# A change to a kernel

A Trainium2 kernel in raw Bass. Each change is traced through the code before it is run; then its result is given, and at the end why.

## The inputs

From the reference program:

~~~python
D_MODEL = 1024
BATCH = 1
SEQ = 256
DEPTH = 2
N_MIXERS = 2
N_MLA = (DEPTH + 1) // 2
N_SSM = DEPTH // 2
MLA_HEADS = 8
QK_NOPE = 128
QK_ROPE = 64
V_DIM = 128
Q_LORA = 256
KV_LORA = 128
ROPE_THETA = 10000.0
Q_BLOCK = 128
SSM_WIDTH = D_MODEL
GROUP_CH = 16
N_GROUPS = SSM_WIDTH // GROUP_CH
STATE = 64
DT_MIN = 0.001
DT_MAX = 0.1
D_FF = 4 * D_MODEL
ALPHA = (2 * DEPTH) ** 0.25
BETA = (8 * DEPTH) ** -0.25
LN_EPS = 1e-5
RMS_EPS = 1e-6
N_A_LAYERS = DEPTH // 2
N_B_LAYERS = DEPTH - N_A_LAYERS
D_FF_2 = 2816
MACARON_WEIGHT = 0.5
D_RNN = D_MODEL
LRU_HEADS = 4
LRU_BLOCK = D_RNN // LRU_HEADS
CONV_WIDTH = 4
LRU_C = 8.0
N_HEADS = 8
HEAD_DIM = D_MODEL // N_HEADS
MOBA_BLOCK = 256
MOBA_TOPK = 3
Q_CHUNK = 16
N_BUCKETS = 32
MAX_DISTANCE = 128
_drawn_inputs = setup_inputs
def setup_inputs(seed=0):
    out = dict(first_inputs(seed))
    for name, value in second_inputs(seed + 1).items():
        if name != "x":
            out[name + "_2"] = value
    return out
def setup_inputs(seed=0):
    import zlib
    import numpy as np
    out = dict(_drawn_inputs(seed))
    spreads = {}
    factors = {'mla_q_norm': 8.0,
     'mla_kv_norm': 8.0,
     'ssm_log_dt': 44.224,
     'ssm_a_re': 64.0,
     'ssm_a_im': 38.08,
     'ssm_b_re': 53.776,
     'ssm_b_im': 53.936,
     'ssm_c_re': 54.44,
     'ssm_c_im': 53.16,
     'ssm_b_glu': 60.66,
     'mlp_b1': 4.431,
     'mod_mix_b': 5.391,
     'mod_ffn_b': 3.03,
     'lru_b_r_2': 8.0,
     'lru_b_i_2': 8.0,
     'ffn2_post_g_2': 2.678}
    for name, (base, spread) in spreads.items():
        noise = np.random.default_rng([zlib.crc32(name.encode()), seed]).standard_normal(out[name].shape)
        drawn = base * np.exp(spread * noise) if base else spread * noise
        out[name] = __import__('jax').numpy.asarray(drawn.astype(out[name].dtype))
    for name, factor in factors.items():
        out[name] = (out[name] * factor).astype(out[name].dtype)
    return out
~~~

## The kernel

This version passes the check below. Parts that the changes do not touch are left out, as marked.

~~~python
from contextlib import ExitStack
import math
import numpy as np
import concourse.bass as bass
from concourse import mybir
F32 = mybir.dt.float32
F32R = mybir.dt.float32r
I32 = mybir.dt.int32
ALU = mybir.AluOpType
ACT = mybir.ActivationFunctionType
P = 128
L = 256
T = L // P
D = 1024
KT = D // P
# ... lines 16 to 25 left out
PAIRS = 32
DUOS = PAIRS // 2
CONV = 4
SBUF_END = 229344
# ... lines 30 to 35 left out
class Steps:
    def __init__(self, eng, sem):
        self.eng, self.sem, self.n = eng, sem, 0
    def did(self, ins):
        self.n += 1
        return ins.then_inc(self.sem, 1)
    def settle(self):
        self.eng.wait_ge(self.sem, self.n)
PHASES = [("mla", 9), ("mlp0", 32), ("s5", 12), ("mlp1", 32), ("ffn10", 33), ("lru", 14), ("ffn20", 33),
          ("kv", 8), ("ffn11", 33), ("att", 8), ("ffn21", 33)]
FIRST = {}
_n = 0
for _name, _k in PHASES:
    FIRST[_name] = _n
# ... lines 50 to 72 left out
        out.extend((c, tt) for c in range(a, b) for tt in range(T))
# ... lines 74 to 99 left out
def passed(c, tt=1):
    return PASS_AT[(c, tt)]
# ... lines 102 to 112 left out
ROW_COUNT = {n: sum(1 for m, s in ROWS[:i + 1] if s == ROWS[i][1]) for i, (n, _) in enumerate(ROWS)}
ROW_INDEX = {n: i for i, (n, _) in enumerate(ROWS)}
BIASED = ["mlp0", "mlp1", "lru"]
# ... lines 116 to 122 stand in the diff
def piece_signal(n):
    return STAGE[n], 16 * len([k for k in range(n + 1) if STAGE[k] == STAGE[n]])
LN_GLUES = ["mla", "mlp0", "s5", "mlp1"]
RMS_GLUES = ["ffn10", "lru", "ffn20", "ffn11", "att", "ffn21"]
X_NORMS = ["mlp1", "ffn10", "lru", "ffn20", "ffn11", "att"]
AFTER_RMS = ["ffn10", "lru", "ffn20", "kv", "ffn11", "att", "ffn21"]
TOK2 = ["lru", "kv", "att"]
def build_program(nc, t, out):
    phases = [n for n, _ in PHASES]
    ctx = ExitStack()
    with ctx:
        def sb(name, shape, dt=F32):
            return ctx.enter_context(nc.sbuf_tensor(name, shape, dt))
        def sem(name):
            return ctx.enter_context(nc.semaphore(name))
        at = -(-(SBUF_END - nc.sbuf_bytes_remaining) // 32) * 32
        operands = sb("operands", [P, 4 * KT * L])
        xhi, xlo, hhi, hlo = (nc.alloc_sbuf_tensor_at(n, [P, KT, L], F32R, offset=at + 4 * KT * L * k)
                              for k, n in enumerate(("xhi", "xlo", "hhi", "hlo")))
        at = -(-(SBUF_END - nc.sbuf_bytes_remaining) // 32) * 32
# ... lines 143 to 145 left out
        X = sb("X", [P, T, D])
        work = sb("work", [P, 8960])
        Y = work[:, 0:2048].rearrange("p (t d) -> p t d", t=T)
        H = work[:, 2048:4096].rearrange("p (t d) -> p t d", t=T)
        TMP = work[:, 4096:6144]
        AR = work[:, 6144:8960]
        mod = sb("mod", [P, 7168])
# ... lines 153 to 163 stand in the diff
        mask = sb("mask", [P, L])
        small = sb("small", [P, 512])
        rope = sb("rope", [P, 2, T, 32])
        ps = ctx.enter_context(nc.psum_tensor("ps", [P, 8, 512], F32))
# ... lines 168 to 170 left out
        bias_store = nc.dram_tensor("bias_store", (HEADS, P * 386), F32, kind="Internal").ap()
        used = [0]
        def col(n):
            used[0] += n
            assert used[0] < 512
            return small[:, used[0] - n:used[0]]
        craw, csil = col(8), col(8)
        stats, mv, nmr = col(24), col(4), col(2)
        ssq, rsq, root, val = col(8), col(8), col(8), col(8)
        eps_ln, eps_rms, eps_rms4 = col(1), col(1), col(1)
        newton, recip = col(2), col(2)
# ... lines 182 to 190 stand in the diff
        lo_done = sem("lo_done")
# ... lines 192 to 200 stand in the diff
        row_used = sem("row_used")
        glue_done = sem("glue_done")
# ... lines 203 to 218 left out
        s5t_ok, s5p_ps, s5p_act, s5p_pool, s5p_dve = sem("s5t_ok"), sem("s5p_ps"), sem("s5p_act"), sem("s5p_pool"), sem("s5p_dve")
# ... lines 220 to 248 left out
        b_in = mod[:, 0:1024].rearrange("p (r q c) -> p r q c", r=2, q=PAIRS)
        b_dg = mod[:, 1024:3072].rearrange("p (m r i c) -> p m r i c", m=KT, r=2, i=4)
        c_pad = mod[:, 3072:5120].rearrange("p (m r n) -> p m r n", m=KT, r=2)
        s5_stage = mod[:, 5120:7168].rearrange("p (m r n) -> p m r n", m=KT, r=2)
# ... lines 253 to 261 stand in the diff
        bl_dg = mod[:, 3072:5120].rearrange("p (m r i c) -> p m r i c", m=KT, r=2, i=4)
        bl_stage = mod[:, 0:2048].rearrange("p (m r n) -> p m r n", m=KT, r=2)
        c_lag = mod[:, 3072:5120].rearrange("p (m r n) -> p m r n", m=KT, r=2)
# ... lines 265 to 355 left out
        mod_b = [t["mod_mix_b"][0], t["mod_ffn_b"][0], t["mod_mix_b"][1], t["mod_ffn_b"][1]]
# ... lines 357 to 366 left out
        def third_tile(f):
            m, q = THIRDS[f]
            return (B[:, :], A[:, :], G[:, m % 2, :])[q]
        def fetch(eng, n):
            m, q = THIRDS[n // 4]
            last = stage_use(n)
            if last is not None:
                eng.wait_ge(piece_used, last + 1)
            src = mod_w[m].rearrange("(k p) n -> p k n", p=P)[:, 2 * (n % 4):2 * (n % 4) + 2, D * q:D * (q + 1)]
            eng.dma_start(stage[STAGE[n]], src).then_inc(piece_in[piece_signal(n)[0]], 16)
# ... lines 377 to 385 left out
        def _(sp):
            def line(c):
                if c >= RAW:
                    sp.wait_ge(pe_pass, passed(c - RAW))
                src, shape = chunks[c]
                sp.dma_start(shaped(raw[:, c % RAW, :], shape), src).then_inc(raw_in[c % RAW], 16)
# ... lines 392 to 398 left out
            def cols(dst, src, s):
                with nc.allow_non_contiguous_dma(reason="short vectors"):
                    sp.dma_start(dst, src.rearrange("(k p) -> p k", p=P)).then_inc(s, 16)
# ... lines 402 to 405 left out
            def rows_between(name, k):
# ... lines 407 to 410 left out
                if name == "mlp1" and k == 0:
                    sp.wait_ge(x_used, DUOS)
                    bias_row("mlp1")
                if name == "mlp0" and k == 20:
                    sp.wait_ge(res_ok, 2)
                    load_row("lg2")
                    load_row("lb2")
                if name == "s5" and k == 8:
                    sp.wait_ge(res_ok, 4)
                    load_row("lg3")
                    load_row("lb3")
                if name == "mlp1" and k == 20:
                    sp.wait_ge(res_ok, 6)
                    load_row("pre_ffn10")
                    load_row("post_ffn10")
                    sp.wait_ge(glue_done, 4)
# ... lines 427 to 429 left out
                if name == "ffn10" and k == 20:
                    bias_row("lru")
                    sp.wait_ge(glue_done, 5)
# ... lines 433 to 439 left out
                        reload_row(r)
                if name == "att" and k == 4:
# ... lines 442 to 458 stand in the diff
                    sp.dma_start(X[:, :, :], t["x"][0].rearrange("(t p) d -> p t d", p=P)).then_inc(x_in, 16)
            line(1)
# ... lines 461 to 490 stand in the diff
                sp.dma_start(out[0, tt * P:(tt + 1) * P, :], X[:, tt, :]).then_inc(out_done, 16)
            sp.wait_ge(out_done, 32)
        @block.tensor
        def _(pe):
# ... lines 495 to 502 left out
            def columns(c, bank):
# ... lines 504 to 509 left out
                last.then_inc(pe_pass, 1)
            def project(name, c, bank, tt, h):
# ... lines 512 to 518 left out
                last.then_inc(pe_pass, 1)
# ... lines 520 to 544 left out
            def turn(name, tt):
# ... lines 546 to 553 left out
                src = Y if name in AFTER_RMS else H
# ... lines 555 to 606 left out
            def token_turn(name, i, tt):
                pe.wait_ge(tok_ok, TOK0[name] + 2 * i + tt + 1)
                src = TMP[:, 512 * (2 * i + tt):512 * (2 * i + tt + 1)] if name == "s5" else tok2[:, tt, :] if name in TOK2 else TMP[:, 512 * tt:512 * (tt + 1)]
# ... lines 610 to 689 left out
            def mla():
# ... lines 691 to 893 left out
            def lru():
# ... lines 895 to 932 left out
                pe.wait_ge(lg_ok, KT)
# ... lines 934 to 948 left out
            def att():
# ... lines 950 to 958 left out
                attention(1, qT2, kT2, V2, False)
                for tt in range(T):
# ... lines 961 to 987 stand in the diff
                cross(name, nxt)
        @block.scalar
        def _(act):
            steps = Steps(act, act_step)
            def hi(c):
# ... lines 993 to 995 left out
                if c >= SPL:
                    act.wait_ge(pe_pass, passed(c - SPL))
                n = width[c]
                act.activation(whi[:, c % SPL, 0:n], raw[:, c % RAW, 0:n], ACT.Copy).then_inc(hi_done, 1)
            def x_hi(name, tt):
                for hf in range(2):
                    act.wait_ge(xt_ps, 4 * XTS[name] + 2 * tt + hf + 1)
                    act.activation(xhi[:, 4 * hf:4 * hf + 4, cols_of(tt)],
                                   ps[:, x_bank(tt, hf), :].rearrange("p (k n) -> p k n", k=4), ACT.Copy).then_inc(xhi_ok, 1)
            def despread(f):
                for n in range(2):
                    act.wait_ge(modb_ps, 2 * f + n + 1)
                    act.activation(third_tile(f)[:, 512 * n:512 * (n + 1)], ps[:, third_banks[f][n], :], ACT.Copy,
                                   bias=1.0 if THIRDS[f][1] else 0.0).then_inc(modb_out, 1)
# ... lines 1010 to 1013 left out
            def warm_sqrt():
                steps.did(act.activation(root[:, 6:7], eps_ln, ACT.Sqrt))
                steps.settle()
# ... lines 1017 to 1058 left out
            def token_copy(name, i, tt, c, scale=None):
                act.wait_ge(pe_pass, passed(c, tt))
                bank = 4 + 2 * (i % 2) + tt
                if name == "s5":
                    dst = TMP[:, 512 * (2 * i + tt):512 * (2 * i + tt + 1)]
                else:
                    dst = tok2[:, tt, :] if name in TOK2 else TMP[:, 512 * tt:512 * (tt + 1)]
                if scale is None:
                    act.activation(dst, ps[:, bank, :], ACT.Copy).then_inc(tok_ok, 1)
                else:
                    act.activation(dst, ps[:, bank, :], ACT.Copy, scale=scale).then_inc(tok_ok, 1)
            def feature_copy(name, i, tt, dst):
# ... lines 1071 to 1077 left out
                act.activation(dst[:, 4 * i:4 * i + 4, cols_of(tt)], ps[:, 4 + 2 * (i % 2) + tt, :].rearrange("p (k n) -> p k n", k=4),
                               ACT.Copy).then_inc(feat_ok, 1)
            def x_scale(name, tt):
                act.wait_ge(x_rsq, 2 * X_NORMS.index(name) + tt + 1)
                return rsq[:, 2 + tt:3 + tt]
# ... lines 1083 to 1089 stand in the diff
                        act.wait_ge(hid_ok, h + 2 * (i - 1) + tt + 1)
                    r = TMP[:, 1024 + 512 * tt:1536 + 512 * tt]
# ... lines 1092 to 1157 left out
            def rope_table():
# ... lines 1159 to 1166 left out
                act.activation(rope[:, 0, :, :], hh, ACT.Copy, scale=-2.0, bias=1.0).then_inc(rope_tab, 1)
            def s5_matrix(q, bank):
                act.wait_ge(s5p_ps, q + 2)
# ... lines 1170 to 1173 left out
                src = ps[:, bank, :].rearrange("p (m r n) -> p m r n", m=2, r=2)
                act.activation(st[:, :, 0, :], src[:, :, 0, :], ACT.Copy)
                act.activation(st[:, :, 1, :], src[:, :, 1, :], ACT.Copy, scale=-1.0 if q < 4 else 1.0).then_inc(s5t_ok, 1)
# ... lines 1177 to 1180 left out
            def same_step():
                act.wait_ge(s5g_ps, 1)
                act.wait_ge(s5p_pool, 6)
                for b in range(2):
                    for i in range(4):
                        a = 32 * i
                        last = act.activation(s5G[a:a + 32, 4 * b:4 * b + 4, a:a + 32],
                                              ps[a:a + 32, 6 + b, :].rearrange("p (m n) -> p m n", m=4)[:, :, a:a + 32], ACT.Copy)
# ... lines 1189 to 1194 stand in the diff
                    steps.did(act.activation(qpT[:, 2 + tt, 0:KVL], ps[:, 4 + tt, QL:QL + KVL], ACT.Square, accum_out=ssq[:, 2 * tt + 1:2 * tt + 2]))
                    steps.settle()
# ... lines 1197 to 1203 left out
                act.activation(kpT, ps[:, 0, L:2 * L], ACT.Copy).then_inc(zhi_ok, 1)
                act.activation(xhi[:, 0:2, :].rearrange("p k l -> p (k l)"), ps[:, 7, :], ACT.Copy).then_inc(zhi_ok, 1)
                for b in range(4):
                    act.wait_ge(k_ps, b + 1)
                    act.activation(kT[:, 2 * b:2 * b + 2, :].rearrange("p h l -> p (h l)"), ps[:, b, :], ACT.Copy).then_inc(k_ok, 1)
                hi(4)
                for g in range(2):
                    for b in range(2):
                        act.wait_ge(q_ps, 2 * g + b + 1)
                        act.activation(qT[:, 4 * g + 2 * b:4 * g + 2 * b + 2, :].rearrange("p h l -> p (h l)"), ps[:, 4 * g + b, :], ACT.Copy).then_inc(q_ok, 1)
                for g in range(2):
                    act.wait_ge(qt_ps, g + 1)
                    act.activation(qpT[:, 2 * g:2 * g + 2, :].rearrange("p r l -> p (r l)"), ps[:, 4 * g + 3, :], ACT.Copy).then_inc(qt_ok, 1)
# ... lines 1217 to 1308 left out
            def lru():
# ... lines 1310 to 1315 left out
                def features(i):
                    for tt in range(T):
                        act.wait_ge(turn_ps, TURN0["lru"] + 2 * i + tt + 1)
                        for j in range(4):
                            m = 4 * i + j
                            src = ps[:, 4 + 2 * (i % 2) + tt, j * P:(j + 1) * P]
# ... lines 1322 to 1381 left out
            def softplus():
# ... lines 1383 to 1385 left out
                act.activation(lam_p, lam_p, ACT.Ln, bias=1.0).then_inc(lam_exp, 1)
# ... lines 1387 to 1401 left out
            def att():
# ... lines 1403 to 1412 left out
                hi(c + 6)
                for tt in range(T):
# ... lines 1415 to 1420 stand in the diff
            act.wait_ge(csil_ok, 1)
            for k in range(KT):
                last = act.activation(csB[:, k, :], ones[:, :], ACT.Copy, scale=csil[:, k:k + 1])
            last.then_inc(csb_ok, 1)
# ... lines 1425 to 1440 stand in the diff
            act.wait_ge(s5p_act, 1)
            act.activation(g0v[:, 2, :], g0v[:, 2, :], ACT.Exp).then_inc(s5p_act, 1)
            hi(0)
            act.wait_ge(s5p_pool, S5P_ANGLE)
            act.activation(rho, g0v[:, 3, :], ACT.Exp).then_inc(s5p_act, 1)
            act.activation(g0v[:, 6, :], g0v[:, 5, :], ACT.Sin)
            act.activation(g0v[:, 7, :], g0v[:, 5, :], ACT.Sin, scale=0.5).then_inc(s5p_act, 1)
            act.wait_ge(s5p_act, 4)
            act.activation(g0v[:, 7, :], g0v[:, 7, :], ACT.Square).then_inc(s5p_act, 1)
            act.wait_ge(s5p_act, 5)
            act.activation(g0v[:, 7, :], g0v[:, 7, :], ACT.Copy, scale=-2.0, bias=1.0).then_inc(s5p_act, 1)
# ... lines 1452 to 1466 left out
        def _(dve):
            steps = Steps(dve, dve_step)
            spare = small[0:1, 511:512]
            def do(ins):
                steps.did(ins)
                steps.settle()
            def lo(c):
                if c >= TOTAL:
                    return
                dve.wait_ge(hi_done, c + 1)
                n = width[c]
                dve.tensor_tensor(wlo[:, c % RAW, 0:n], raw[:, c % RAW, 0:n], whi[:, c % SPL, 0:n].bitcast(F32),
                                  ALU.subtract).then_inc(lo_done, 1)
# ... lines 1480 to 1494 left out
            def x_lo(name, tt):
                for hf in range(2):
                    dve.wait_ge(xhi_ok, 4 * XTS[name] + 2 * tt + hf + 1)
                    rest(xlo[:, 4 * hf:4 * hf + 4, cols_of(tt)], ps[:, x_bank(tt, hf), :].rearrange("p (k n) -> p k n", k=4),
                         xhi[:, 4 * hf:4 * hf + 4, cols_of(tt)]).then_inc(xt_ok, 1)
# ... lines 1500 to 1517 left out
            def ln_glue(name, tt):
# ... lines 1519 to 1540 left out
                dst, s = (H, h_ready) if k < 4 else (X, x_half)
                for hf in range(2):
                    c = slice(512 * hf, 512 * (hf + 1))
                    dve.scalar_tensor_tensor(dst[:, tt, c], H[:, tt, c], rsq[:, tt:tt + 1], B[:, c], ALU.mult, ALU.add).then_inc(s, 1)
# ... lines 1545 to 1547 left out
                if tt:
                    if k < 4:
                        dve.wait_ge(h_ready, 4 * XTS[nxt] + 4)
                    dve.memset(spare, 0.0).then_inc(glue_done, 1)
                    dve.wait_ge(glue_done, k + 1)
            def vectors(k):
# ... lines 1554 to 1558 left out
                do(dve.tensor_tensor(A[:, :], A[:, :], GA[:, :], ALU.mult))
            def residual(k):
                for tt in range(T):
# ... lines 1562 to 1571 stand in the diff
                dve.scalar_tensor_tensor(acc, w[:, 1, :], csil[:, 2 * kk + 1:2 * kk + 2], acc, ALU.mult, ALU.add).then_inc(piece_used, 1)
                dve.wait_ge(piece_used, n + 1)
            def rms_glue(name, nxt, tt):
                post, n = "post_" + name, RMS_GLUES.index(name)
                w = 4.0 if name in FFNS else 1.0
                dve.wait_ge(pe_pass, passed(last_chunk(name), tt))
                if tt == 0:
                    row_wait(dve, post)
                dve.tensor_tensor(Y[:, tt, 512:], ps[:, 2 * tt + 1, :], row(post)[:, 512:], ALU.mult).then_inc(acc_half, 1)
                dve.wait_ge(acc_ssq, 4 * n + 2 * tt + 1)
                dve.tensor_tensor(Y[:, tt, 0:512], ps[:, 2 * tt, :], row(post)[:, 0:512], ALU.mult).then_inc(acc_free, 1)
# ... lines 1583 to 1586 left out
                for hf in range(2):
                    c = slice(512 * hf, 512 * (hf + 1))
                    dve.scalar_tensor_tensor(X[:, tt, c], Y[:, tt, c], rsq[:, tt:tt + 1], X[:, tt, c], ALU.mult, ALU.add).then_inc(
# ... lines 1590 to 1706 left out
                return last
            def mla():
# ... lines 1709 to 1715 stand in the diff
                    dve.scalar_tensor_tensor(zn[:, tt, QL:QL + KVL], ps[:, zb, QL:QL + KVL], rsq[:, 2 * tt + 1:2 * tt + 2],
                                             G[:, 1, QL:QL + KVL], ALU.mult, ALU.mult)
# ... lines 1718 to 1726 left out
                output_lag()
                lo(4)
# ... lines 1729 to 1738 stand in the diff
                        if tt == 0:
# ... lines 1740 to 1750 stand in the diff
                wide = lambda k: g0v[:, k, :].rearrange("p (m i o) -> p m i o", i=4, o=1).to_broadcast([P, KT, 4, 32])
                quads = lambda x: x.rearrange("p m (i c) -> p m i c", i=4)
# ... lines 1753 to 1758 left out
                do(dve.tensor_tensor(o_re, o_re, tmp, ALU.add))
                do(dve.tensor_tensor(tmp, re, wide(10), ALU.mult))
# ... lines 1761 to 1767 stand in the diff
                dve.wait_ge(lam_exp, 1)
                do(dve.tensor_scalar(lam_n, lru_lam, -1.0, 0.0, ALU.mult, ALU.max))
                do(dve.tensor_tensor(lam_n, lam_n, lam_p, ALU.add))
                do(dve.tensor_scalar(lam_p, lam_n, 8.0, None, ALU.mult))
                do(dve.tensor_scalar(lam_n, lam_n, -8.0, None, ALU.mult))
            def attention(n):
# ... lines 1774 to 1777 left out
                for i in range(HEADS + 3):
# ... lines 1779 to 1791 left out
                    if 1 <= i <= HEADS:
                        h, e = i - 1, HEADS * n + i - 1
                        s = h % 3
                        dve.wait_ge(exp_ok, e + 1)
                        do(dve.reciprocal(newton[:, 0:2], atts[:, 2 * s:2 * s + 2]))
# ... lines 1797 to 1811 stand in the diff
                def both(ap):
                    return ap.rearrange("p (q o k) -> p q o k", q=2, o=1).to_broadcast([P, 2, 2, P])
# ... lines 1814 to 1817 left out
                def out_tile(m):
                    dve.wait_ge(x_used, 2 * m + 2)
                    dve.scalar_tensor_tensor(yT[:, m, :], uT[:, m, :], dskip[:, m:m + 1], ps[:, 2 + m % 2, 0:L], ALU.mult, ALU.add).then_inc(y_ok, 1)
# ... lines 1821 to 1886 left out
            def lru():
# ... lines 1888 to 1901 left out
                hf = lambda ap, q: ap[:, 4 * q:4 * q + 4, :]
# ... lines 1903 to 1961 left out
            def att():
                c = FIRST["att"]
                for j in range(3, 7):
                    lo(c + j)
# ... lines 1966 to 1972 stand in the diff
                steps.did(dve.tensor_scalar(ang[:, 32 * tt:32 * tt + 32], invf, posf[:, tt:tt + 1], None, ALU.mult))
            steps.settle()
            do(dve.tensor_scalar(turns, ang, 1 / TWO_PI, MAGIC, ALU.mult, ALU.add))
            do(dve.tensor_scalar(turns, turns, -MAGIC, None, ALU.add))
            do(dve.scalar_tensor_tensor(red, turns, -PI_A, ang, ALU.mult, ALU.add))
# ... lines 1978 to 1988 stand in the diff
                    do(dve.scalar_tensor_tensor(H[:, tt, c], ps[:, 2 + hf, :], 1.0, X[:, tt, c], ALU.add, ALU.mult))
                    dve.tensor_tensor(H[:, tt, c], H[:, tt, c], ps[:, hf, :], ALU.add).then_inc(h_ready, 1)
# ... lines 1991 to 1999 stand in the diff
                if name in run:
                    run[name]()
# ... lines 2002 to 2005 left out
        def _(pool):
            steps = Steps(pool, pool_step)
            TT, TS = pool.tensor_tensor, pool.tensor_scalar
# ... lines 2009 to 2018 stand in the diff
                return lambda dst: TT(dst, tmp, y, op)
            steps.did(pool.memset(ones[:, :], 1.0))
            for e, value in ((eps_ln, 1e-5), (eps_rms, 1e-6), (eps_rms4, 4e-6)):
# ... lines 2022 to 2035 stand in the diff
                             ldt_rows.rearrange("q (g o) -> q g o", o=1).to_broadcast([PAIRS, 2, 64])).then_inc(s5p_pool, 1)
# ... lines 2037 to 2047 left out
            TS(v(5), v(5), 3.1415925, -3.1415925, ALU.min, ALU.max).then_inc(s5p_pool, 1)
            pool.wait_ge(s5p_pool, S5P_ANGLE)
# ... lines 2050 to 2056 left out
            pool.wait_ge(s5p_dve, 1)
# ... lines 2058 to 2119 left out
            def relative_bias():
# ... lines 2121 to 2132 left out
                pool.dma_start(bias_store[:, 0:P * 385].rearrange("h (q m) -> h q m", m=385)[:, :, 0:384],
                               vrev_store.rearrange("h (o m) -> h o m", o=1).to_broadcast([HEADS, P, 384])).then_inc(bias_stored, 16)
                pool.wait_ge(bias_stored, 16)
            def load_bias():
                pool.wait_ge(hg_lo, 2)
                src = bias_store[:, P - 1:P - 1 + P * 384].rearrange("h (q m) -> q h m", m=384)[:, :, 0:L]
# ... lines 2139 to 2144 stand in the diff
            open_third(3)
            fetch(pool, 15)
            pool.wait_ge(glue_done, 2)
# ... lines 2148 to 2151 left out
            pool.wait_ge(piece_used, 28)
            for j in range(2):
                pool.dma_start(mod[:, 2048 * j:2048 * (j + 1)], s5_store[2 + j]).then_inc(s5_loaded, 16)
            pool.wait_ge(pe_pass, passed(last_chunk("mlp0")))
            for j in range(2):
                pool.dma_start(operands[:, 4096 + 2048 * j:4096 + 2048 * (j + 1)], s5_store[j]).then_inc(s5_loaded, 16)
            pool.wait_ge(glue_done, 3)
# ... lines 2159 to 2179 left out
~~~

## The check

Each version is built for the chip and then run in the instruction-level simulator with its race detector on. The run must end, and the outputs must be finite and agree with the reference within bounds. A version can fail by a data race, a semaphore race, a deadlock, NaN or inf, wrong values, a read of memory that it has not written, or a refusal by the build. The simulator fills memory that was never written with NaN and refuses most reads of bytes that still belong to an earlier tile. The race detector takes semaphore waits and drains, with what follows from them, as order. Queue order serves between TensorE's matmuls and transposes, except in the row-tile case below; on another engine it does not order a compute instruction's write after an earlier compute instruction's read, whatever the distance. It also counts as data races, when nothing orders them, two engines on one PSUM bank and 32-partition quadrant, reads included; two matmuls from different row tiles of one tiling mode into one bank and quadrant; and two Pool instructions in which different Q7 cores both read or both write the same 16 partitions, the cores being counted from each operand's start partition. A wait on an engine's compute instruction covers its earlier compute instructions. Most reads of SBUF or PSUM bytes last written under another tensor's name are refused, padding included.

## Change 1, to the kernel above

~~~diff
--- before.py
+++ after.py
@@ -116,7 +116,7 @@
 S5P_ANGLE = 2
 THIRDS = [(0, 2), (1, 0), (1, 1), (1, 2), (2, 0), (2, 1), (2, 2), (3, 0), (3, 1), (3, 2)]
 THIRD_AT = {t: i for i, t in enumerate(THIRDS)}
-STAGE = [n % 2 if n < 4 else 5 + n % 2 if n < 12 else 2 + (n - 12) % 3 for n in range(4 * len(THIRDS))]
+STAGE = [n % 2 if n < 4 else 5 + (n - 4) % 3 if n < 12 else 2 + (n - 12) % 3 for n in range(4 * len(THIRDS))]
 def stage_use(n):
     same = [k for k in range(n) if STAGE[k] == STAGE[n]]
     return same[-1] if same else None
@@ -153,11 +153,20 @@
         G = sb("G", [P, 2, D])
         A = sb("A", [P, D])
         B = sb("B", [P, D])
-        GA = sb("GA", [P, D])
-        BA = sb("BA", [P, D])
+        gain_bias = sb("gain_bias", [P, 2 * D])
+        GA, BA = gain_bias[:, 0:D], gain_bias[:, D:2 * D]
         row_slots = [GA[:, :], BA[:, :], G[:, 0, :], A[:, :], B[:, :], G[:, 1, :]]
         wide_row = sb("wide_row", [P, D])
         brow = {"mlp0": mod[0:1, 6144:7168], "mlp1": wide_row[0:1, :], "lru": wide_row[0:1, :]}
+        mod_row = [BA[32 * n:32 * n + 1, :] for n in range(2)]
+        vec_stage = mod[:, 5120:5376]
+        vec_rows, at = [], 0
+        for src in (t["ssm_d"][0], t["ssm_b_glu"][0], t["mlp_b1"][0], t["mlp_b1"][1], t["lru_b_in_2"][0],
+                    *(t["lru_conv_w_2"][0, j] for j in range(CONV)), t["lru_conv_b_2"][0],
+                    t["lru_b_r_2"][0], t["lru_b_i_2"][0], t["lru_lambda_2"][0]):
+            n = src.shape[0] // P
+            vec_rows.append((vec_stage[at % P:at % P + n, P * (at // P):P * (at // P + 1)], src))
+            at += n
         csB = wide_row[:, :].rearrange("p (k n) -> p k n", k=KT)
         ident = sb("ident", [P, P])
         ones = sb("ones", [P, P])
@@ -182,9 +191,11 @@
         posi, posf = col(2), col(2)
         invf = col(32)
         rho, th, th_hi, th_lo = col(PAIRS), col(PAIRS), col(PAIRS), col(PAIRS)
-        dskip, bglu, b1c = col(8), col(8), col(64)
-        lru_bin, lru_conv, lru_cb = col(16), col(32), col(8)
-        lru_br, lru_bi, lru_lam, lam_n, lam_p = col(8), col(8), col(8), col(8), col(8)
+        vectors = col(160)
+        cut = lambda a, n: vectors[:, a:a + n]
+        dskip, bglu, b1c, lru_bin, lru_conv = cut(0, 8), cut(8, 8), cut(16, 64), cut(80, 16), cut(96, 32)
+        lru_cb, lru_br, lru_bi, lru_lam = cut(128, 8), cut(136, 8), cut(144, 8), cut(152, 8)
+        lam_n, lam_p = col(8), col(8)
         attm, atts = col(8), col(8)
         raw_in = [sem(f"raw_in{i}") for i in range(RAW)]
         hi_done = sem("hi_done")
@@ -192,9 +203,10 @@
         pe_pass = sem("pe_pass")
         x_in, c_in, small_in, small2_in, s5_in = sem("x_in"), sem("c_in"), sem("small_in"), sem("small2_in"), sem("s5_in")
         s5a_in, s5g_ps, s5g_ok, s5_lag = sem("s5a_in"), sem("s5g_ps"), sem("s5g_ok"), sem("s5_lag")
-        m0_in = [sem(f"m0_in{i}") for i in range(4)]
-        m0_used, m0_done, modb0_in, csb_ok = sem("m0_used"), sem("m0_done"), sem("modb0_in"), sem("csb_ok")
+        m0_in = [sem(f"m0_in{i}") for i in range(8)]
+        m0_sum, m0_done, modb0_in, csb_ok = sem("m0_sum"), sem("m0_done"), sem("modb0_in"), sem("csb_ok")
         piece_in = [sem(f"piece_in{i}") for i in range(9)]
+        pos_in, vec_ok, mod_clear = sem("pos_in"), sem("vec_ok"), sem("mod_clear")
         piece_used, third_in = sem("piece_used"), sem("third_in")
         modb_ps, modb_out = sem("modb_ps"), sem("modb_out")
         row_in = [sem(f"row_in{i}") for i in range(6)]
@@ -253,9 +265,10 @@
         a_rows = work[0:PAIRS, 8192:8576].rearrange("p (k n) -> p k n", k=3)
         g0v = G[:, 1, 384:864].rearrange("p (k n) -> p k n", n=PAIRS)
         m0 = [w.rearrange("p (k n) -> p k n", k=2) for w in
-              (H.rearrange("p t d -> p (t d)"), TMP, AR[:, 0:2048], Y.rearrange("p t d -> p (t d)"))]
+              (operands[:, 0:2048], operands[:, 2048:4096], H.rearrange("p t d -> p (t d)"), TMP, AR[:, 0:2048],
+               Y.rearrange("p t d -> p (t d)"), operands[:, 4096:6144], operands[:, 6144:8192])]
         stage = [operands[:, 4096:6144], operands[:, 6144:8192], mod[:, 0:2048], mod[:, 2048:4096], mod[:, 4096:6144],
-                 operands[:, 0:2048], operands[:, 2048:4096]]
+                 operands[:, 0:2048], operands[:, 2048:4096], gain_bias[:, :]]
         stage = [w.rearrange("p (k n) -> p k n", k=2) for w in stage]
         bu1 = wide_row[:, 0:512].rearrange("p (q c) -> p q c", q=PAIRS)
         bu2 = wide_row[:, 512:1024].rearrange("p (q c) -> p q c", q=PAIRS)
@@ -442,17 +455,13 @@
                     for r in ("pre_ffn21", "post_ffn21"):
                         reload_row(r)
             cols(craw, t["c"][0], c_in)
-            for n, r in enumerate((GA, BA)):
-                sp.dma_start(r[0:1, :], mod_b[0][D * n:D * (n + 1)].rearrange("(o n) -> o n", o=1)).then_inc(modb0_in, 16)
-            with nc.allow_non_contiguous_dma(reason="short vectors"):
-                sp.dma_start(posi.bitcast(I32), t["positions"][0].rearrange("(t p) -> p t", p=P)).then_inc(small_in, 16)
-            sp.dma_start(invf, t["inv_freq"].rearrange("(o n) -> o n", o=1).to_broadcast([P, 32])).then_inc(small_in, 16)
             w0 = mod_w[0].rearrange("(k p) n -> p k n", p=P)
             for n in range(8):
-                third, kk = n // 4, n % 4
-                if n >= 4:
-                    sp.wait_ge(m0_used, n - 3)
-                sp.dma_start(m0[n % 4], w0[:, 2 * kk:2 * kk + 2, D * third:D * (third + 1)]).then_inc(m0_in[n % 4], 16)
+                third, kk = n % 2, n // 2
+                sp.dma_start(m0[n], w0[:, 2 * kk:2 * kk + 2, D * third:D * (third + 1)]).then_inc(m0_in[n], 16)
+                if n == 3:
+                    for dst, src in vec_rows:
+                        sp.dma_start(dst, src.rearrange("(k p) -> k p", p=P)).then_inc(small2_in, 16)
                 if n == 5:
                     line(0)
                 if n == 6:
@@ -461,30 +470,38 @@
             line(2)
             sp.dma_start(G[:, 1, 0:QL], t["mla_q_norm"].to_broadcast([P, QL])).then_inc(small_in, 16)
             sp.dma_start(G[:, 1, QL:QL + KVL], t["mla_kv_norm"].to_broadcast([P, KVL])).then_inc(small_in, 16)
+            for r, src in enumerate((t["ssm_b_re"][0], t["ssm_b_im"][0])):
+                sp.dma_start(b_in[:, r, :, :], src.rearrange("(q g) p c -> (g p) q c", g=2)).then_inc(s5_in, 16)
+            sp.wait_ge(mod_clear, 1)
+            for r, src in enumerate((t["ssm_c_re"][0], t["ssm_c_im"][0])):
+                v = src.rearrange("(m i g) c p -> i g c m p", m=KT, i=4)
+                for i in range(4):
+                    for g in range(2):
+                        a = 32 * i + 16 * g
+                        sp.dma_start(c_pad[a:a + 16, :, r, 64 * g:64 * g + 64], v[i, g]).then_inc(s5_in, 16)
+            line(3)
+            line(4)
+            sp.wait_ge(glue_done, 1)
             fetch(sp, 0)
             fetch(sp, 1)
-            for c in range(3, 7):
-                line(c)
-            sp.wait_ge(glue_done, 1)
+            line(5)
+            line(6)
+            fetch(sp, 6)
+            line(7)
+            line(8)
+            sp.wait_ge(pe_pass, passed(4))
+            for n in (4, 5, 2, 3, 7, 8, 9):
+                fetch(sp, n)
+            line(9)
+            fetch(sp, 10)
+            fetch(sp, 11)
+            sp.wait_ge(piece_used, 10)
             load_row("lg1")
             load_row("lb1")
-            line(7)
-            fetch(sp, 2)
-            fetch(sp, 3)
-            line(8)
-            sp.wait_ge(pe_pass, passed(4))
-            for n in range(4, 8):
-                fetch(sp, n)
-            for dst, src in ((dskip, t["ssm_d"][0]), (bglu, t["ssm_b_glu"][0]), (b1c[:, 0:32], t["mlp_b1"][0]),
-                             (b1c[:, 32:64], t["mlp_b1"][1]), (lru_bin, t["lru_b_in_2"][0]), (lru_cb, t["lru_conv_b_2"][0]),
-                             (lru_br, t["lru_b_r_2"][0]), (lru_bi, t["lru_b_i_2"][0]), (lru_lam, t["lru_lambda_2"][0]),
-                             *((lru_conv[:, 8 * j:8 * j + 8], t["lru_conv_w_2"][0, j]) for j in range(CONV))):
-                cols(dst, src, small2_in)
-            for n in range(8, 12):
-                fetch(sp, n)
             for name in phases[1:]:
                 for k in range(dict(PHASES)[name]):
-                    line(FIRST[name] + k)
+                    if FIRST[name] + k > 9:
+                        line(FIRST[name] + k)
                     rows_between(name, k)
             for tt in range(T):
                 sp.wait_ge(final_ok, 2 * tt + 2)
@@ -961,27 +978,37 @@
                     down(c + 4, 0, tt, first=True)
             def halves(ap, n):
                 return [ap[:, 512 * q:512 * (q + 1)] for q in range(n)]
+            def bias0(third):
+                for hf, r in enumerate(halves(mod_row[third], 2)):
+                    pe.matmul(ps[:, 2 * third + hf, :], ones[32 * third:32 * third + 1, :], r, start=True, stop=False)
+            def scale0(kk):
+                n = 2 * kk + 1
+                pe.wait_ge(m0_in[n], 16)
+                for hf in range(2):
+                    for k in range(2):
+                        last = pe.matmul(ps[:, 2 + hf, :], csB[:, 2 * kk + k, :], m0[n][:, k, 512 * hf:512 * (hf + 1)],
+                                         start=False, stop=(kk == 3 and k == 1))
+                    if kk == 3:
+                        last.then_inc(m0_done, 1)
             pe.wait_ge(const_ok, 1)
             pe.wait_ge(modb0_in, 32)
-            for b, half_row in enumerate(halves(GA, 2) + halves(BA, 2)):
-                pe.matmul(ps[:, b, :], ones[0:1, :], half_row[0:1, :], start=True, stop=False)
+            bias0(1)
             pe.wait_ge(csb_ok, 1)
-            for n in range(8):
-                third, kk = n // 4, n % 4
-                pe.wait_ge(m0_in[n % 4], 16 * (n // 4 + 1))
-                for hf in range(2):
-                    for k in range(2):
-                        last = pe.matmul(ps[:, 2 * third + hf, :], csB[:, 2 * kk + k, :], m0[n % 4][:, k, 512 * hf:512 * (hf + 1)],
-                                         start=False, stop=(kk == 3 and k == 1))
-                    if n == 7 and hf == 0:
-                        last.then_inc(m0_done, 1)
-                last.then_inc(m0_used if n < 7 else m0_done, 1)
-                if n == 4:
-                    pe.wait_ge(s5a_in, 48)
-                    pe.wait_ge(s5p_pool, 1)
-                    for k in range(3):
-                        last = pe.transpose(ps[:, 7, k * P:k * P + PAIRS], a_rows[:, k, :], ident[0:PAIRS, 0:PAIRS])
-                    last.then_inc(s5p_ps, 1)
+            scale0(0)
+            bias0(0)
+            pe.wait_ge(s5a_in, 48)
+            pe.wait_ge(s5p_pool, 1)
+            for k in range(3):
+                pe.transpose(ps[:, 7, k * P:k * P + PAIRS], a_rows[:, k, :], ident[0:PAIRS, 0:PAIRS])
+            pe.wait_ge(small2_in, 16 * len(vec_rows))
+            pe.transpose(ps[:, 6, 0:P], vec_stage[:, 0:P], ident[:, :])
+            pe.transpose(ps[:, 6, P:P + 32], vec_stage[0:32, P:2 * P], ident[0:32, 0:32]).then_inc(s5p_ps, 1)
+            scale0(1)
+            scale0(2)
+            pe.wait_ge(m0_sum, 4)
+            for hf in range(2):
+                pe.matmul(ps[:, hf, :], ones[:, :], GA[:, 512 * hf:512 * (hf + 1)], start=False, stop=True)
+            scale0(3)
             run = {"mla": mla, "s5": s5, "lru": lru, "kv": kv, "att": att}
             for name, nxt in zip(phases, phases[1:] + [None]):
                 run[name]() if name in run else (mlp if name in MLPS else ffn)(name)
@@ -1083,7 +1110,7 @@
             def mlp(name):
                 l, h, c = MLPS.index(name), HID0[name], FIRST[name]
                 if l == 0:
-                    act.wait_ge(small2_in, 16 * 13)
+                    act.wait_ge(vec_ok, 1)
                 def hidden(i, tt):
                     act.wait_ge(turn_ps, TURN0[name] + 2 * i + tt + 1)
                     if i:
@@ -1189,6 +1216,7 @@
                     last.then_inc(s5g_ok, 1)
             def mla():
                 hi(2)
+                warm_sqrt()
                 for tt in range(T):
                     act.wait_ge(pe_pass, passed(1, tt))
                     act.activation(qpT[:, tt, 0:QL], ps[:, 4 + tt, 0:QL], ACT.Square, accum_out=ssq[:, 2 * tt:2 * tt + 1])
@@ -1415,6 +1443,11 @@
                     feature_copy("att", 1, tt, qT2)
                 attention(1)
                 hi(c + 7)
+            for n, r in enumerate(mod_row):
+                act.dma_start(r, mod_b[0][D * n:D * (n + 1)].rearrange("(o n) -> o n", o=1)).then_inc(modb0_in, 16)
+            with nc.allow_non_contiguous_dma(reason="short vectors"):
+                act.dma_start(posi.bitcast(I32), t["positions"][0].rearrange("(t p) -> p t", p=P)).then_inc(pos_in, 16)
+            act.dma_start(invf, t["inv_freq"].rearrange("(o n) -> o n", o=1).to_broadcast([P, 32])).then_inc(pos_in, 16)
             act.wait_ge(c_in, 16)
             act.activation(csil, craw, ACT.Silu).then_inc(csil_ok, 1)
             act.wait_ge(const_ok, 1)
@@ -1425,16 +1458,9 @@
             for k, src in enumerate((t["ssm_a_re"][0], t["ssm_a_im"][0])):
                 act.dma_start(a_rows[:, k, :], src.rearrange("(q g) p -> q (g p)", g=2)).then_inc(s5a_in, 16)
             act.dma_start(ldt_rows, t["ssm_log_dt"][0].rearrange("(q g) -> q g", g=2)).then_inc(s5a_in, 16)
-            for r, src in enumerate((t["ssm_b_re"][0], t["ssm_b_im"][0])):
-                act.dma_start(b_in[:, r, :, :], src.rearrange("(q g) p c -> (g p) q c", g=2)).then_inc(s5_in, 16)
-            for r, src in enumerate((t["ssm_c_re"][0], t["ssm_c_im"][0])):
-                v = src.rearrange("(m i g) c p -> i g c m p", m=KT, i=4)
-                for i in range(4):
-                    for g in range(2):
-                        a = 32 * i + 16 * g
-                        act.dma_start(c_pad[a:a + 16, :, r, 64 * g:64 * g + 64], v[i, g]).then_inc(s5_in, 16)
             rope_table()
             act.wait_ge(s5p_ps, 1)
+            act.activation(vectors, ps[:, 6, 0:160], ACT.Copy).then_inc(vec_ok, 1)
             for k in range(3):
                 last = act.activation(g0v[:, k, :], ps[:, 7, k * P:k * P + PAIRS], ACT.Copy)
             last.then_inc(s5p_act, 1)
@@ -1562,10 +1588,22 @@
                     do(dve.scalar_tensor_tensor(X[:, tt, :], Y[:, tt, :], mv[:, 2 * tt:2 * tt + 1], GA[:, :], ALU.subtract, ALU.mult))
                     dve.scalar_tensor_tensor(X[:, tt, :], X[:, tt, :], rsq[:, tt:tt + 1], BA[:, :], ALU.mult, ALU.add).then_inc(res_ok, 1)
                 dve.wait_ge(res_ok, 2 * k)
+            def first_shift(kks):
+                acc = GA[:, :]
+                for kk in kks:
+                    n = 2 * kk
+                    dve.wait_ge(m0_in[n], 16)
+                    w = m0[n]
+                    if kk == 0:
+                        do(dve.tensor_scalar(acc, w[:, 0, :], csil[:, 0:1], None, ALU.mult))
+                    else:
+                        dve.wait_ge(m0_sum, kk)
+                        do(dve.scalar_tensor_tensor(acc, w[:, 0, :], csil[:, n:n + 1], acc, ALU.mult, ALU.add))
+                    dve.scalar_tensor_tensor(acc, w[:, 1, :], csil[:, n + 1:n + 2], acc, ALU.mult, ALU.add).then_inc(m0_sum, 1)
             def piece(n):
                 f, kk = n // 4, n % 4
                 if kk == 0:
-                    dve.wait_ge(third_in, 16 * (f + 1))
+                    dve.wait_ge(third_in, 16 * max(f + 1, 3))
                 dve.wait_ge(piece_in[piece_signal(n)[0]], piece_signal(n)[1])
                 acc, w = third_tile(f), stage[STAGE[n]]
                 do(dve.scalar_tensor_tensor(acc, w[:, 0, :], csil[:, 2 * kk:2 * kk + 1], acc, ALU.mult, ALU.add))
@@ -1709,7 +1747,7 @@
                 for tt in range(T):
                     dve.wait_ge(z_sq, tt + 1)
                     if tt == 0:
-                        dve.wait_ge(small_in, 64)
+                        dve.wait_ge(small_in, 32)
                     rsqrt(2 * tt, 2)
                     zb = 4 + tt
                     dve.scalar_tensor_tensor(zn[:, tt, 0:QL], ps[:, zb, 0:QL], rsq[:, 2 * tt:2 * tt + 1], G[:, 1, 0:QL], ALU.mult, ALU.mult)
@@ -1729,10 +1767,7 @@
                 for tt in range(T):
                     dve.wait_ge(v_ps, 1) if tt == 0 else dve.wait_ge(pe_pass, passed(2))
                     dve.tensor_copy(V[:, tt, :], ps[:, 4 + 2 * tt:6 + 2 * tt, :].rearrange("p b n -> p (b n)")).then_inc(v_ok, 1)
-                piece(0)
                 for g in range(2):
-                    if g:
-                        piece(1)
                     dve.wait_ge(pe_pass, passed(3 + g))
                     for tt in range(T):
                         last = rotate([qp_tok[:, g, tt, :]], ps[:, 4 * g + 2, tt * L:(tt + 1) * L], tt, 4)
@@ -1740,11 +1775,12 @@
                             do(last)
                     last.then_inc(qp_ok, 1)
                     dve.wait_ge(qp_ok, g + 1)
-                lo(5)
                 attention(0)
+                for n in (7, 8, 9):
+                    piece(n)
                 lo(8)
-                piece(10)
-                piece(11)
+                for n in (10, 11):
+                    piece(n)
             def output_lag():
                 dve.wait_ge(s5t_ok, 4)
                 dve.wait_ge(s5p_pool, 3)
@@ -1761,7 +1797,7 @@
                 dve.tensor_tensor(o_im, o_im, tmp, ALU.subtract).then_inc(s5_lag, 1)
                 dve.wait_ge(s5_lag, 1)
             def decay():
-                dve.wait_ge(small2_in, 16 * 13)
+                dve.wait_ge(vec_ok, 1)
                 do(dve.tensor_scalar(lam_p, lru_lam, -1.0, None, ALU.mult))
                 dve.tensor_tensor(lam_n, lam_p, lru_lam, ALU.max).then_inc(lam_ok, 1)
             def softplus():
@@ -1797,15 +1833,17 @@
                         dve.tensor_scalar(sms[:, s, 0:P], sms[:, s, 0:P], newton[:, 0:1], None, ALU.mult)
                         dve.tensor_scalar(sms[:, s, P:3 * P], sms[:, s, P:3 * P], newton[:, 1:2], None, ALU.mult).then_inc(p_ok, 1)
                         dve.wait_ge(p_ok, e + 1)
+                    if n == 0:
+                        if i < 4 or i in (5, 7):
+                            piece(min(i, 4) if i < 7 else 5)
+                        if i in (4, 6, 7):
+                            lo({4: 5, 6: 6, 7: 7}[i])
                     if i >= 3:
                         h, e = i - 3, HEADS * n + i - 3
                         dve.wait_ge(o_hi, e + 1)
                         rest(hlo[:, h, :], ps[:, 4 + h % 2, 0:L], hhi[:, h, :]).then_inc(o_ok, 1)
-                    if n == 0:
-                        if i in (4, 7):
-                            lo(6 if i == 4 else 7)
-                        elif i < 10:
-                            piece(i + 2 if i < 4 else i + 1 if i < 7 else i)
+                    if n == 0 and i == 8:
+                        piece(6)
             def s5():
                 c = FIRST["s5"]
                 lo(c + 3)
@@ -1966,7 +2004,8 @@
                 attention(1)
                 lo(c + 7)
             dve.wait_ge(csil_ok, 1)
-            dve.wait_ge(small_in, 32)
+            first_shift((0,))
+            dve.wait_ge(pos_in, 32)
             do(dve.tensor_copy(posf, posi.bitcast(I32)))
             ang, turns, red = (work[:, k:k + 64] for k in (8768, 8832, 8640))
             for tt in range(T):
@@ -1978,11 +2017,12 @@
             do(dve.scalar_tensor_tensor(red, turns, -PI_B, red, ALU.mult, ALU.add))
             do(dve.scalar_tensor_tensor(red, turns, -PI_C, red, ALU.mult, ALU.add))
             dve.tensor_scalar(red, red, 3.1415925, -3.1415925, ALU.min, ALU.max).then_inc(rope_r, 1)
-            dve.wait_ge(s5p_pool, S5P_ANGLE)
-            dve.reciprocal(g0v[:, 8, :], g0v[:, 8, :]).then_inc(s5p_dve, 1)
+            first_shift(range(1, 4))
             lo(0)
             dve.wait_ge(x_in, 16)
             for tt in range(T):
+                if tt:
+                    x_lo("mla", 0)
                 for hf in range(2):
                     dve.wait_ge(m0_done, hf + 1)
                     c = slice(512 * hf, 512 * (hf + 1))
@@ -1991,9 +2031,10 @@
             dve.wait_ge(h_ready, 4)
             dve.memset(spare, 0.0).then_inc(glue_done, 1)
             dve.wait_ge(glue_done, 1)
-            x_lo("mla", 0)
             lo(1)
             x_lo("mla", 1)
+            dve.wait_ge(s5p_pool, S5P_ANGLE)
+            dve.reciprocal(g0v[:, 8, :], g0v[:, 8, :]).then_inc(s5p_dve, 1)
             lo(2)
             run = {"mla": mla, "s5": s5, "lru": lru, "kv": kv, "att": att}
             for name, nxt in zip(phases, phases[1:] + [None]):
@@ -2009,10 +2050,12 @@
             def do(ins):
                 steps.did(ins)
                 steps.settle()
+            def bias_third(f):
+                m, q = THIRDS[f]
+                pool.dma_start(third_tile(f)[0:1, :], mod_b[m][D * q:D * (q + 1)].rearrange("(o n) -> o n", o=1)).then_inc(third_in, 16)
             def open_third(f):
-                m, q = THIRDS[f]
                 do(pool.memset(third_tile(f), 0.0))
-                pool.dma_start(third_tile(f)[0:1, :], mod_b[m][D * q:D * (q + 1)].rearrange("(o n) -> o n", o=1)).then_inc(third_in, 16)
+                bias_third(f)
                 pool.wait_ge(third_in, 16 * (f + 1))
             def axpy(x, a, y, tmp, op=ALU.add):
                 do(TS(tmp, x, a, 0.0, ALU.mult, ALU.add))
@@ -2022,14 +2065,17 @@
                 steps.did(pool.memset(e, value))
             steps.did(pool.memset(ident[:, :], 0.0))
             steps.did(pool.memset(mask[:, :], 0.0))
-            steps.did(pool.memset(mod[:, 1024:5120], 0.0))
             steps.settle()
             steps.did(pool.affine_select(out=ident[:, :], in_=ident[:, :], compare_op=ALU.not_equal, fill=1.0, base=0,
                                          pattern=[[-1, P]], channel_multiplier=1))
             pool.affine_select(out=mask[:, P:], in_=mask[:, P:], compare_op=ALU.is_ge, fill=NEG, base=0,
                                pattern=[[-1, P]], channel_multiplier=1).then_inc(const_ok, 1)
+            pool.memset(mod[:, 1024:5120], 0.0).then_inc(mod_clear, 1)
             for f in range(3):
-                open_third(f)
+                steps.did(pool.memset(third_tile(f), 0.0))
+            steps.settle()
+            for f in range(3):
+                bias_third(f)
             v = lambda k: g0v[:, k, :]
             pool.wait_ge(s5a_in, 48)
             pool.tensor_copy(a_rows[:, 2, :].rearrange("q (g p) -> q g p", g=2),
@@ -2139,6 +2185,7 @@
                 pool.dma_start(relb, src).then_inc(bias_in, 16)
             for kept in s5_kept:
                 pool.wait_ge(kept, 16)
+            pool.wait_ge(piece_used, 11)
             for n in range(12, 15):
                 fetch(pool, n)
             pool.wait_ge(pe_pass, passed(5))
~~~

### Trace

1. Hunks in order.
   - `STAGE`: pieces 4..11 rotate over stages 5, 6, 7.
   - GA and BA become halves of `gain_bias`. `mod_row` sits at BA partitions 0 and 32, and `vec_stage` is `mod[:, 5120:5376]` with 13 `vec_rows`.
   - Columns of `small` are regrouped in `vectors`. Semaphores: `m0_in` grows to 8; `m0_sum`, `pos_in`, `vec_ok` and `mod_clear` are new; `m0_used` goes.
   - `m0` has eight buffers, four of them in `operands`. `stage[7]` is `gain_bias`.
   - SP: new order of m0 loads, vector rows, S5 parameters, lines and fetches. Line 9 moves forward.
   - PE: `bias0`, `scale0`, vector transposes into bank 6, and a ones-by-GA sum into banks 0 and 1.
   - ACT: small DMAs, the `vectors` copy, `warm_sqrt`, and changed waits.
   - DVE: `first_shift`, pieces moved into and after attention, `x_lo("mla", 0)` between the H tiles, reciprocal later.
   - Pool: thirds cleared together, `mod_clear`, and a wait for `piece_used` 11.

2. Do the stage counts still match? Pieces 4..11 take stages 5,6,7,5,6,7,5,6. Fetch 6 goes before 4 and 5, but each stage still gets its pieces in rising order (stage 7: 6, then 9), so `piece_signal` gives 16 then 32. `stage_use` makes fetch 7 wait for 5, fetch 8 for 6, fetch 9 for 7, fetch 10 for 8 and fetch 11 for 9. `piece_in` has 9 entries, so index 7 exists. Counts agree.

3. Do the vectors land in the right columns? Row counts are 8, 8, 32, 32, 16, four times 8 (128 in all), then 8, 8, 8, 8. No entry crosses row 128. The offsets 0, 8, 16, 80, 96, 128, 136, 144, 152 match `cut`. The two transposes read rows 0..127 and rows 0..31, all written by 13 DMAs, and `small2_in` is awaited at 208. Bank 6 columns 0:160 are all written. `small` uses 160+16 columns where it used 176. Inside DVE, `def vectors(k)` is a local name; ACT reads the outer one. Closed.

4. Is the first modulation still right? Loads use `third, kk = n % 2, n // 2`. DVE takes n=0,2,4,6 with `csil[:, n]` and `csil[:, n + 1]`, the right k rows. After kk=0 `m0_sum` is 1; kk=1 waits 1; kk=3 leaves 4. PE waits 4, then ones times GA sums 128 partitions onto the bias row in banks 0 and 1 with `start=False`. PE takes n=1,3,5,7 into banks 2 and 3. H = (scale+1)·X + shift holds. The unsettled second write of each step is followed by a wait for `m0_sum` equal to kk.

5. Do the K=1 bias matmuls collide by row tile? `bias0(1)` uses partition 32 for banks 2,3; `bias0(0)` uses partition 0 for banks 0,1. The setup's next matmuls there, those of `scale0` and the ones-by-GA sum, have K=128, a different tiling mode. The race condition needs two row tiles of one mode in one bank, which no printed pair forms. Operands start together at 32 or at 0.

6. Are the m0 buffers free when overwritten? `operands` underlies xhi, xlo, hhi, hlo. ACT writes xhi only after the turn of H. H waits for `m0_done`, which PE raises after `m0_sum` 4, so DVE's reads and PE's earlier ones are over. H itself is m0[2] and sits behind the same wait. Fetches 0, 1 and 6 wait `glue_done` 1, covering m0[6], m0[7], GA and BA. The new names are written before being read, so no stale-name read appears.

7. Can moving the reciprocal lose an order on banks 6 and 7? Formerly DVE waited for `S5P_ANGLE`, hence for ACT's copy from bank 7, before making H. Now DVE may make H tile 0 before ACT reads banks 6 and 7. For tile 1, `x_lo("mla", 0)` waits for `xhi_ok`. If, as its place suggests, ACT's `x_hi` follows the copies in program order, they are covered. For tile 0 the answer turns on `x_bank(0, hf)` and on PE's waits ahead of that turn, both left out: banks 4 and 5 are safe, while 6 or 7 would be a race if PE had not waited for ACT's copies. Banks 0..3 are impossible, since DVE still reads them for tile 1. The lines do not settle it.

8. Is there a cycle through `x_lo` inside the H loop? PE turns tile 0 on its two `h_ready` increments. ACT needs `s5p_pool` 2, which Pool raises before waiting for `s5p_dve`. DVE supplies `s5p_dve` after `x_lo("mla", 1)`. ACT's printed waits never exceed `S5P_ANGLE` = 2 before that; its last setup lines are left out. No printed cycle.

9. Pieces inside attention: stages 0 and 1 are hhi and hlo. Piece 3 (stage 1) is read at i=3 before `rest(hlo[:, 0, :]...)`, with `piece_used` settled by its wait. Piece 2 (stage 0) is read at i=2, while ACT writes hhi head 0 for the `o_hi` that DVE needs at i=3. Can ACT write earlier, as `p_ok` 1 comes at i=1? ACT's loop is left out. If it follows the three-step lag of DVE, it first takes the exponent of head 3, which needs DVE's i=3 part and so follows piece 2. A plausible order, not shown.

10. Progress of SP and DVE. Fetches 2 and 3 wait for pieces 0 and 1 at i=0 and i=1. Fetch 7 needs piece 4 (i=5), fetch 8 piece 5 (i=7), fetch 9 piece 6 (i=8). Pieces 7..9 follow attention. `lo(5)`, `lo(6)`, `lo(7)` at i=4, 6, 7 serve chunks after the two q chunks 3 and 4, and their lines are issued before the `passed(4)` wait. Line 9 follows fetch 9 and is skipped once by `> 9`. Rows lg1 and lb1 wait for `piece_used` 10, thus after piece 9 has left `gain_bias`. No cycle.

11. Pool and parameters. Three third DMAs share `third_in`, but DVE waits for 48, the full sum, and the fourth brings 64. The Trainium skill's DMA page warns that intermediate counts do not tell which bytes have landed when DMAs in flight share a semaphore; the maximum with 3 respects that. Position DMAs give `pos_in` 32 and the norms `small_in` 32. Waiting for `piece_used` 11 at Pool needs nothing further from Pool.

12. Forecast: the arithmetic, counts and stage reuse close. The riskiest new access is piece 2 in hhi's bytes beside ACT's first head output, with the tile 0 turn over banks 6 and 7 next. Both rest on unprinted lines; `if i < 4 or i in (5, 7)` set ahead of `if i >= 3` fits the first. A pass is likelier; if it fails, a data race is the nearest outcome.

Verdict before the run: it passes the check (chance of passing: 70 in 100).

### Result

The version passed the check. It also gave the right result on a Trainium2 chip.

## Why change 1 passed

A near version failed with a semaphore race:

~~~text
SemaphoreRace: SP (I-83) increments semaphore 111:small_in from 32 to 48 and is not ordered after DVE (I-11536)'s wait for it >= 32, which can be met by Activation (I-9294) (incremented it to 16), Activation (I-9295) (incremented it to 32) and also by Activation (I-9295) (incremented it to 32) and this update: on hardware the wait may pass after either.
~~~

From that version to this one:

~~~diff
--- before.py
+++ after.py
@@ -207,5 +207,5 @@
         m0_sum, m0_done, modb0_in, csb_ok = sem("m0_sum"), sem("m0_done"), sem("modb0_in"), sem("csb_ok")
         piece_in = [sem(f"piece_in{i}") for i in range(9)]
-        vec_ok, mod_clear = sem("vec_ok"), sem("mod_clear")
+        pos_in, vec_ok, mod_clear = sem("pos_in"), sem("vec_ok"), sem("mod_clear")
         piece_used, third_in = sem("piece_used"), sem("third_in")
         modb_ps, modb_out = sem("modb_ps"), sem("modb_out")
@@ -1447,6 +1447,6 @@
                 act.dma_start(r, mod_b[0][D * n:D * (n + 1)].rearrange("(o n) -> o n", o=1)).then_inc(modb0_in, 16)
             with nc.allow_non_contiguous_dma(reason="short vectors"):
-                act.dma_start(posi.bitcast(I32), t["positions"][0].rearrange("(t p) -> p t", p=P)).then_inc(small_in, 16)
-            act.dma_start(invf, t["inv_freq"].rearrange("(o n) -> o n", o=1).to_broadcast([P, 32])).then_inc(small_in, 16)
+                act.dma_start(posi.bitcast(I32), t["positions"][0].rearrange("(t p) -> p t", p=P)).then_inc(pos_in, 16)
+            act.dma_start(invf, t["inv_freq"].rearrange("(o n) -> o n", o=1).to_broadcast([P, 32])).then_inc(pos_in, 16)
             act.wait_ge(c_in, 16)
             act.activation(csil, craw, ACT.Silu).then_inc(csil_ok, 1)
@@ -1748,5 +1748,5 @@
                     dve.wait_ge(z_sq, tt + 1)
                     if tt == 0:
-                        dve.wait_ge(small_in, 64)
+                        dve.wait_ge(small_in, 32)
                     rsqrt(2 * tt, 2)
                     zb = 4 + tt
@@ -2006,5 +2006,5 @@
             dve.wait_ge(csil_ok, 1)
             first_shift((0,))
-            dve.wait_ge(small_in, 32)
+            dve.wait_ge(pos_in, 32)
             do(dve.tensor_copy(posf, posi.bitcast(I32)))
             ang, turns, red = (work[:, k:k + 64] for k in (8768, 8832, 8640))
~~~

The position and frequency loads moved from the SP queue to the Activation queue, while the two norm loads stayed on SP. That move is where the order could break.

In the near version all four incremented `small_in`, and DVE waited `dve.wait_ge(small_in, 32)` before reading `posi`. The message shows two Activation increments reaching 32, and an SP update from 32 to 48 that nothing orders after that wait or after both of those increments. The wait for 32 could therefore be met by one Activation load plus one norm load, with `posi` or `invf` not yet landed.

This version gives the pair its own semaphore: `.then_inc(pos_in, 16)` twice, read by `dve.wait_ge(pos_in, 32)`. The norms alone raise `small_in`, and `dve.wait_ge(small_in, 32)` in `mla` now asks for their full sum. Each wait equals the total of its semaphore, so no mixture of increments can meet it.

The race rule comes from the message. The Trainium skill's DMA page gives the same arithmetic: with DMAs in flight sharing a semaphore, an intermediate value does not tell which bytes have landed. The earlier kernel had the same shared semaphore with waits for 32 and 64, but all four loads were on SP. The norms followed m0 loads gated by `sp.wait_ge(m0_used, n - 3)`; PE raises that semaphore after its wait on `m0_in` for m0 loads which SP issued behind the two loads that DVE's wait for 32 counts.

The trace in hindsight. The forecast was right. Step 11 touched the deciding place, "Position DMAs give `pos_in` 32 and the norms `small_in` 32", but only as a count; it did not say why the split was needed, though it applied that rule to `third_in`. Steps 7 and 9 rested on left-out lines (`x_bank`, ACT's attention loop) and step 8 on unprinted setup lines. The result settles them for the simulator: no race or deadlock was reported there, and the chip run was correct.

To carry over. When some of the DMAs that raise one semaphore move to another engine's queue, check every wait below that semaphore's full sum for increments from the other queue that could meet it.
